# A change to a kernel

A Trainium2 kernel in raw Bass. Each change is traced through the code before it is run; then its result is given, and at the end why.

## The inputs

From the reference program:

~~~python
D_MODEL = 2048
BATCH = 1
SEQ = 256
DEPTH = 1
N_MIXERS = 2
N_META = 16
CONV_WIDTH = 31
HEAD_DIM = 64
N_HEADS = D_MODEL // HEAD_DIM
N_KV_HEADS = N_HEADS // 8
GROUP = N_HEADS // N_KV_HEADS
WINDOW = 128
BLOCK = 128
N_BUCKETS = 32
MAX_DISTANCE = 128
D_FF = ((8 * D_MODEL + 3 * 256 - 1) // (3 * 256)) * 256
QKV_WIDTH = (N_HEADS + 2 * N_KV_HEADS) * HEAD_DIM
RMS_EPS = 1e-6
LN_EPS = 1e-5
NEG_INF = -1e30
CHUNK = 64
CONV_WIDTH_2 = 1024
CONV_K = 3
SGU_WIDTH = 1024
SGU_HEADS = 8
SGU_HEAD_DIM = SGU_WIDTH // SGU_HEADS
SGU_BLOCK = 128
N_BRANCH = 2
IN_COLS = 3 * CONV_WIDTH_2 + 2 * SGU_WIDTH + N_BRANCH * D_MODEL
N_GROUPS = 4
EXPERTS_PER_GROUP = 4
N_EXPERTS = N_GROUPS * EXPERTS_PER_GROUP
TOP_K_INNER = 2
D_EXPERT = D_MODEL // 4
EPS = 1e-6
_drawn_inputs = setup_inputs
def setup_inputs(seed=0):
    out = dict(first_inputs(seed))
    for name, value in second_inputs(seed + 1).items():
        if name != "x":
            out[name + "_2"] = value
    return out
def setup_inputs(seed=0):
    import zlib
    import numpy as np
    out = dict(_drawn_inputs(seed))
    spreads = {}
    factors = {'norm_ffn_post': 3.191,
     'norm_mix_g_2': 3.529,
     'sgu_ln_g_2': 8.0,
     'sgu_ln_b_2': 29.941,
     'sgu_b_s_2': 6.987,
     'norm_ffn_g_2': 4.716,
     'b_router_group_2': 4.571,
     'b_router_expert_2': 64.0,
     'norm_final_g_2': 7.892}
    for name, (base, spread) in spreads.items():
        noise = np.random.default_rng([zlib.crc32(name.encode()), seed]).standard_normal(out[name].shape)
        drawn = base * np.exp(spread * noise) if base else spread * noise
        out[name] = jnp.asarray(drawn.astype(out[name].dtype))
    for name, factor in factors.items():
        out[name] = (out[name] * factor).astype(out[name].dtype)
    return out
~~~

## The kernel

This version passes the check below. Parts that the changes do not touch are left out, as marked.

~~~python
from contextlib import ExitStack, contextmanager
import concourse.bass as bass
from concourse import mybir
ALU = mybir.AluOpType
ACT = mybir.ActivationFunctionType
AX_X = mybir.AxisListType.X
F32 = mybir.dt.float32
F32R = mybir.dt.float32r
BF16 = mybir.dt.bfloat16
I32 = mybir.dt.int32
P = 128
PANEL = 2048
RING = 4
BANK = 512
ds = bass.ds
class Tally:
    def __init__(self, sem):
        self.sem, self.base, self.k = sem, 0, 0
    def mark(self, instruction):
        instruction.then_inc(self.sem, 1)
        self.k += 1
    def wait(self, eng, back=0):
        eng.wait_ge(self.sem, self.base + (self.k - back))
@contextmanager
def rounds(eng, count, *counted):
    before = [t.k for t, _ in counted]
    assert all(isinstance(t.base, int) and t.base == 0 for t, _ in counted)
    with eng.Fori(0, count) as i:
        for t, per in counted:
            t.base = i * per
        yield i
    for (t, per), k in zip(counted, before):
        assert t.k == k + per, (t.k - k, per)
        t.base, t.k = 0, k + per * count
# ... lines 35 to 41 left out
):
    D = x.shape[2]
    T = x.shape[1]
    META = meta_tokens.shape[0]
    TM = META + T
    KT = D // P
    TOK = T // P
    NC = D // BANK
    FF = ffn_w_down.shape[1]
    FT = FF // P
    TAPS = conv_w_dw.shape[1]
    PAD = TAPS - 1 - META
    EXT = PAD + TM
# ... lines 55 to 57 left out
    HEADS = sgu_w_s_2.shape[1]
    SBLK = sgu_w_s_2.shape[2]
    HALF = SBLK // 2
    GROUPS = w_router_group_2.shape[2]
# ... lines 62 to 68 left out
    assert T == 2 * P and D == PANEL and SW == HEADS * P and SBLK == P and PAD >= 0 and CW == SW
    A = 0
    B = A + 2 * KT
    C = B + KT
# ... lines 73 to 75 left out
    BG = CH + 2 * CT
    U = BG + CT
    GT = U + CT
    UP = GT + 2 * KT
    G = UP + 2 * CT
# ... lines 81 to 87 stand in the diff
    ctx = ExitStack()
    with ctx:
        arena_at = -(-nc.sbuf_base // 32) * 32
        def sb(name, shape, dt=F32):
            return ctx.enter_context(nc.sbuf_tensor(name, shape, dt))
        def sem(name):
            return ctx.enter_context(nc.semaphore(name))
        BIG = FT * T
        big = sb("big", [P, BIG])
        MR = 2 * KT * P + 2 * D + 2 * P + 2 * P + 2 * 2 * ET * P
        moe_r = nc.alloc_sbuf_tensor_at("moe_r", [P, MR], F32R, offset=arena_at)
        moe_f = nc.alloc_sbuf_tensor_at("moe_f", [P, BIG - MR], F32, offset=arena_at + 4 * MR)
        raw = sb("raw", [P, RING, PANEL])
        whi = sb("whi", [P, 2, PANEL], F32R)
        wlo = sb("wlo", [P, 2, PANEL], F32R)
        xT = sb("xT", [P, KT * 2 * TM], F32R)
        h = sb("h", [P, TOK, D])
        tmp = sb("tmp", [P, TOK, D])
        gB = sb("gB", [P, D])
        act = sb("act", [P, 2, 2, T], F32R)
        vT = sb("vT", [P, 6, P])
        ident = sb("ident", [P, P])
        ones = sb("ones", [P, P])
        wsT = sb("wsT", [P, HEADS, P])
        bsB = sb("bsB", [P, HEADS, P])
        wr = sb("wr", [P, KT, GROUPS + EXPERTS])
        wk = sb("wk", [P, 7 * T])
        st = sb("st", [P, 96])
# ... lines 116 to 118 left out
        ps = ctx.enter_context(nc.psum_tensor("ps", [P, 8, BANK], F32))
# ... lines 120 to 123 left out
        uext = big[:, 0:KT * EXT].rearrange("p (k c) -> p k c", k=KT)
        conv_at = KT * EXT + 32
        cv = big[:, conv_at:conv_at + KT * T].rearrange("p (k c) -> p k c", k=KT)
        stage_at = conv_at + KT * T
        vst = big[:, stage_at:stage_at + 6 * P].rearrange("p (r c) -> p r c", r=6)
        wst = big[:, stage_at + 6 * P:stage_at + 6 * P + HEADS * P].rearrange("p (r c) -> p r c", r=HEADS)
# ... lines 130 to 138 left out
        xs = wk[:, 2 * T:5 * T].rearrange("p (s c) -> p s c", s=3)
        sg = wk[:, 5 * T:7 * T].rearrange("p (s c) -> p s c", s=2)
        sgA = wk[:, 0:2 * TM].rearrange("p (s c) -> p s c", s=2)
        meanb, rstdb = wk[:, 0:T], wk[:, T:2 * T]
        xg = moe_r[:, 0:2 * KT * P].rearrange("p (o k c) -> p o k c", o=2, k=KT)
        yh = moe_r[:, 2 * KT * P:2 * KT * P + 2 * D].rearrange("p (o c) -> p o c", o=2)
        S_at = 2 * KT * P + 2 * D
# ... lines 146 to 151 left out
        tok_rows = tmp[:, 0, :]
        gsl = tmp[:, 1, 0:DE]
        hid = tmp[:, 1, DE:2 * DE]
        V_PRE, V_BIN, V_BDW, V_LG, V_LB, V_FPRE, V_MIX2 = 0, 16, 48, 64, 80, 96, 112
        V_DW = P
        V_CW2 = 5 * P
# ... lines 158 to 163 stand in the diff
        rsB = (tmp[:, 0, 0:T], big[:, pext_at + 2 * (T + 2):pext_at + 2 * (T + 2) + T])
        rs_d = tmp[:, 1, 0:T].rearrange("p (t c) -> p t c", t=TOK)
        assert pext_at + 2 * (T + 2) + T <= BIG
        usq_scr = big[:, 0:8 * BANK].rearrange("p (b c) -> p b c", b=8)
        x_d = tmp[:, 0, 0:T].rearrange("p (t c) -> p t c", t=TOK)
        meta_d = tmp[0:META, 0, T:T + META]
# ... lines 170 to 173 left out
        hi_ready = sem("hi_ready")
        lo_pool = sem("lo_pool")
# ... lines 176 to 184 left out
        gain_in = sem("gain_in")
# ... lines 186 to 189 left out
        ws_turned = sem("ws_turned")
        ws_ready = sem("ws_ready")
        ssq_ready = sem("ssq_ready")
        root_ready = sem("root_ready")
# ... lines 194 to 196 left out
        turned = sem("turned")
        xhi_ready = sem("xhi_ready")
        xlo_ready = sem("xlo_ready")
        pad_ready = sem("pad_ready")
        sig_a = sem("sig_a")
# ... lines 202 to 211 stand in the diff
        open_done = sem("open_done")
        act_hi = sem("act_hi")
        act_lo = sem("act_lo")
        tok_done = sem("tok_done")
        post_done = sem("post_done")
# ... lines 217 to 278 left out
        meta_sq = sem("meta_sq")
# ... lines 280 to 288 left out
        dve_own = sem("dve_own")
# ... lines 290 to 295 left out
        def _(sp):
# ... lines 297 to 317 left out
            taps = conv_w_dw[0].rearrange("t (k p) -> (t k) p", p=P)
# ... lines 319 to 395 left out
            extra = nc.sync.value_load(sti[0:1, 0:1], min_val=GROUPS, max_val=GROUPS + 1)
# ... lines 397 to 400 left out
            for half in range(2):
                at = half * (D // 2)
                for t, done in enumerate((fin_t0, fin_t1)):
                    sp.wait_ge(done, 2 * half + 2)
                    sp.dma_start(out[0, t * P:(t + 1) * P, at:at + D // 2], tmp[:, t, at:at + D // 2]).then_inc(out_done, 16)
            sp.wait_ge(out_done, 64)
        @block.gpsimd
        def _(pool):
            own = Tally(pool_own)
            own.mark(pool.memset(ident[:, :], 0.0))
            pool.memset(ones[:, :], 1.0).then_inc(ones_ready, 1)
            pool.memset(zrow[:, :], 0.0).then_inc(ones_ready, 1)
            own.wait(pool)
            pool.affine_select(out=ident[:, :], in_=ident[:, :], compare_op=ALU.not_equal, fill=1.0, base=0,
# ... lines 415 to 425 stand in the diff
            pool.dma_start(brow[:, GROUPS:GROUPS + EXPERTS], b_router_expert_2.to_broadcast([P, EXPERTS])).then_inc(bias_in, 16)
            pool.wait_ge(turned, 16)
            pool.dma_start(gB[0:1, :], conv_b_out).then_inc(gain_in, 16)
            pool.wait_ge(open_done, 1)
            pool.dma_start(gB[:, :], norm_mix_post.to_broadcast([P, D])).then_inc(gain_in, 16)
            def lo(n, s, added):
                pool.wait_ge(add_done, added)
                pool.wait_ge(hi_ready, n + s + 1)
                pool.tensor_tensor(wlo[:, s, :], raw[:, s, :], whi[:, s, :], ALU.subtract).then_inc(lo_pool, 1)
            lo(C, 0, 8)
            lo(C, 1, 8)
            pool.wait_ge(post_done, 8)
            pool.dma_start(gB[:, :], norm_ffn_post.to_broadcast([P, D])).then_inc(gain_in, 16)
            lo(ZV, 0, 16)
            lo(ZV, 1, 16)
            pool.wait_ge(post_done, 16)
            pool.dma_start(gB[:, 0:SW], sgu_ln_g_2.to_broadcast([P, SW])).then_inc(gain_in, 16)
            pool.dma_start(gB[:, SW:2 * SW], sgu_ln_b_2.to_broadcast([P, SW])).then_inc(gain_in, 16)
            pool.wait_ge(v_ready, 2)
            pool.dma_start(gB[:, :], norm_ffn_g_2.to_broadcast([P, D])).then_inc(gain_in, 16)
# ... lines 446 to 452 left out
            own.wait(pool)
# ... lines 454 to 458 left out
            pool.wait_ge(gain_in, 96)
            for t in range(TOK):
                for c in range(NC):
                    pool.wait_ge(add_done, 16 + t * NC + c + 1)
                    pool.tensor_tensor(tmp[:, t, c * BANK:(c + 1) * BANK], h[:, t, c * BANK:(c + 1) * BANK],
                                       gB[:, c * BANK:(c + 1) * BANK], ALU.mult).then_inc(xn_ready, 1)
            pool.wait_ge(xn_ready, 8)
            pool.dma_start(gB[:, :], norm_final_g_2.rearrange("(a d) -> a d", a=1).to_broadcast([P, D])).then_inc(gain_in, 16)
            pool.wait_ge(gain_in, 112)
            for c in range(NC):
                pool.wait_ge(fin_added, 2 * c + 2)
                pool.tensor_tensor(tmp[:, 1, c * BANK:(c + 1) * BANK], h[:, 1, c * BANK:(c + 1) * BANK],
                                   gB[:, c * BANK:(c + 1) * BANK], ALU.mult).then_inc(fin_gained, 1)
        @block.scalar
        def _(a):
            own = Tally(act_own)
            fn = nc.scalar.activation
            def hi(n, s):
# ... lines 477 to 479 left out
                fn(whi[:, s % 2, :], raw[:, s % RING, :], ACT.Copy).then_inc(hi_ready, 1)
            def expert_hi(n, s):
                a.wait_ge(whi_used, n + (s - 1 - MOE))
                a.wait_ge(lo_ready, n + (s - 1 - B))
                a.wait_ge(raw_in[s % RING], n * 4 + (16 * (s // RING) + 16))
                fn(whi[:, s % 2, :], raw[:, s % RING, :], ACT.Copy).then_inc(hi_ready, 1)
            def root(src, dst, scale, eps):
                fn(dst, src, ACT.Sqrt, bias=eps, scale=scale).then_inc(root_ready, 1)
# ... lines 488 to 492 left out
            a.dma_start(gB[0:META, :], meta_tokens).then_inc(meta_in, 16)
            for src, at in ((norm_mix_pre, V_PRE), (conv_b_in, V_BIN), (conv_b_dw, V_BDW), (conv_ln_g, V_LG),
                            (conv_ln_b, V_LB), (norm_ffn_pre, V_FPRE), (norm_mix_g_2, V_MIX2)):
                r = src.rearrange("a (k p) -> (a k) p", p=P)
                a.dma_start(vst[at:at + r.shape[0], 0, :], r).then_inc(vec_first, 16)
# ... lines 498 to 503 left out
            a.wait_ge(meta_sq, 2)
            root(st[:, SS:SS + 3], st[:, RT:RT + 3], 1.0 / D, st[:, EPS_AT:EPS_AT + 1])
            a.wait_ge(vec_ready, 1)
            for k in range(KT):
                if k == 2:
                    hi(0, 0)
                if k == 10:
                    hi(0, 1)
# ... lines 512 to 518 stand in the diff
                        a.wait_ge(glu_done, g * 2 + (m + 2 - 1))
                    hi(g * 4, s + 2)
# ... lines 521 to 548 stand in the diff
                fn(sg[:, s % 2, :], xs[:, s % 2, :], ACT.Sigmoid).then_inc(zs_ready, 1)
            def split_act(src, step, s, panel, ready=None):
                if ready is not None:
                    a.wait_ge(ready[0], ready[1])
                if panel is not None:
                    a.wait_ge(mm_done, panel - 1)
                fn(act[:, s % 2, 0, :], src, ACT.Copy).then_inc(act_hi, 1)
            def tile_of(v, j, s):
                if isinstance(j, int):
                    return v[:, j + s, :]
                return v[:, ds(j + s, 1), :].rearrange("p a c -> p (a c)")
# ... lines 560 to 577 left out
            def post(q, n):
                warm(q)
                for b in range(TOK * NC):
# ... lines 581 to 584 left out
                    fn(usq_scr[:, b, :], ps[:, b, :], ACT.Square, accum_out=st[:, SSQ + b:SSQ + b + 1]).then_inc(ssq_ready, 1)
                    if b in (NC, TOK * NC - 1):
                        u = b // NC - (b == NC)
                        a.wait_ge(var_ready, 3 + 2 * q + u + 1)
                        bias = st[:, BIAS2 + u:BIAS2 + u + 1] if q else st[:, EPS_AT:EPS_AT + 1]
# ... lines 590 to 604 left out
            def turn(count, gain, bank, n, panels):
                for k in range(KT):
# ... lines 607 to 610 left out
                    fn(xT5[:, k, 0:T], ps[:, b, k % 2 * T:k % 2 * T + T], ACT.Copy,
                       scale=vcol[:, gain + k:gain + k + 1]).then_inc(xhi_ready, 1)
# ... lines 613 to 618 left out
            def half(f, s, bank):
# ... lines 620 to 655 left out
            for b in range(4):
                fn(vscr[:, b * BANK:(b + 1) * BANK], ps[:, b, :], ACT.Square,
                   scale=st[:, RS2 + b // 2:RS2 + b // 2 + 1]).then_inc(vsq, 1)
# ... lines 659 to 747 left out
            def token_hi(q):
                for t in range(TOK):
                    a.wait_ge(xn_ready, t * NC + q + 1)
                    a.wait_ge(rscale_ready, t + 1)
                    fn(tH[:, t, q * BANK:(q + 1) * BANK], tmp[:, t, q * BANK:(q + 1) * BANK], ACT.Copy,
                       scale=st[:, RS + t:RS + t + 1]).then_inc(thi_ready, 1)
# ... lines 754 to 863 left out
        def _(v):
            own = Tally(dve_own)
            V = nc.vector
            def lo(n, s):
                v.wait_ge(hi_ready, n + (s + 1))
                V.tensor_tensor(wlo[:, s % 2, :], raw[:, s % RING, :], whi[:, s % 2, :], ALU.subtract).then_inc(lo_ready, 1)
# ... lines 870 to 874 left out
            def tile_of(t, j, s):
                if isinstance(j, int):
                    return t[:, j + s, :]
                return t[:, ds(j + s, 1), :].rearrange("p a c -> p (a c)")
            V.memset(st[:, 0:EPS_AT], 0.0).then_inc(var_ready, 1)
            V.memset(st[:, EPS_AT:EPS_AT + 1], RMS_EPS).then_inc(var_ready, 1)
            V.memset(st[:, LN_EPS_AT:LN_EPS_AT + 1], LN_EPS).then_inc(var_ready, 1)
            v.wait_ge(var_ready, 1)
            v.wait_ge(meta_in, 16)
            V.tensor_tensor(tmp[0:META, 1, :], gB[0:META, :], gB[0:META, :], ALU.mult).then_inc(meta_sq, 1)
            v.wait_ge(meta_sq, 1)
            V.reduce_sum(st[0:META, SS + 2:SS + 3], tmp[0:META, 1, :], AX_X).then_inc(meta_sq, 1)
            v.wait_ge(vec_turned, 1)
            V.tensor_copy(vT[:, 0, :], ps[:, 7, 0:P]).then_inc(vec_ready, 1)
            v.wait_ge(root_ready, 1)
            V.reciprocal(st[:, RS:RS + 3], st[:, RT:RT + 3]).then_inc(scale_ready, 1)
            v.wait_ge(scale_ready, 1)
            V.tensor_scalar(meta_d, ident[0:META, 0:META], st[0:META, RS + 2:RS + 3], None, ALU.mult).then_inc(scale_ready, 1)
            for t in range(TOK):
                V.tensor_scalar(x_d[:, t, :], ident[:, :], st[:, RS + t:RS + t + 1], None, ALU.mult).then_inc(scale_ready, 1)
            for k in range(KT):
                v.wait_ge(xhi_ready, k + 1)
                V.scalar_tensor_tensor(out=xTA[:, k, TM:2 * TM], in0=ps[:, k % 4, 0:TM],
                                       scalar=vcol[:, V_PRE + k:V_PRE + k + 1], in1=xTA[:, k, 0:TM],
                                       op0=ALU.mult, op1=ALU.subtract).then_inc(xlo_ready, 1)
            v.wait_ge(vec_turned, 2)
            V.tensor_copy(flat(vT[:, 1:5, :])[:, 0:TAPS * KT], ps[:, 7, 0:TAPS * KT])
            V.tensor_copy(vT[:, 5, 0:3 * CT + KT], ps[:, 6, 0:3 * CT + KT]).then_inc(vec_ready, 1)
            v.sem_inc(glu_done, 2)
            v.wait_ge(pad_ready, 1)
            def glu(g, m):
                v.wait_ge(sig_a, g * 2 + (m + 1))
# ... lines 907 to 961 stand in the diff
                V.tensor_tensor(t, t, sg[:, s % 2, :], ALU.mult).then_inc(u_ready, 1)
            def split_act(src, s, count):
                v.wait_ge(act_hi, count)
                V.tensor_tensor(act[:, s % 2, 1, :], src, act[:, s % 2, 0, :], ALU.subtract).then_inc(act_lo, 1)
# ... lines 966 to 973 stand in the diff
                        split_act(xs[:, s % 2, :], s, j + (S_B + s + 3))
                    if not last:
                        norm_tile(j, s + 4)
                    if not (last and s >= 2):
                        lo(j + B, s + 2)
                    if not last:
# ... lines 980 to 986 stand in the diff
                def gained(b):
                    v.wait_ge(ssq_ready, 2 + 10 * q + b + 1)
                    t, c = divmod(b, NC)
                    V.tensor_tensor(tmp[:, t, c * BANK:(c + 1) * BANK], ps[:, b, :],
                                    gB[:, c * BANK:(c + 1) * BANK], ALU.mult).then_inc(post_done, 1)
                def added(t):
                    v.wait_ge(root_ready, 2 + 4 * q + t + 1)
                    own.mark(V.reciprocal(st[:, RS + t:RS + t + 1], st[:, RT + t:RT + t + 1]))
                    own.wait(v)
                    v.wait_ge(post_done, 8 * q + NC * (t + 1))
                    for c in range(NC):
                        hc = h[:, t, c * BANK:(c + 1) * BANK]
                        V.scalar_tensor_tensor(out=hc, in0=tmp[:, t, c * BANK:(c + 1) * BANK], scalar=st[:, RS + t:RS + t + 1],
                                               in1=hc, op0=ALU.mult, op1=ALU.add).then_inc(add_done, 1)
                v.wait_ge(gain_in, gain)
# ... lines 1002 to 1011 left out
            def row_scales(q):
                for t in range(TOK):
                    v.wait_ge(root_ready, 2 + 4 * q + 2 + t + 1)
# ... lines 1015 to 1019 left out
                for t in range(TOK):
                    V.tensor_scalar(rs_d[:, t, :], ident[:, :], st[:, RS2 + t:RS2 + t + 1], None, ALU.mult).then_inc(rs_diag, 1)
            def pool_lo(count):
                v.wait_ge(lo_pool, count)
                v.sem_inc(lo_ready, 1)
# ... lines 1025 to 1058 left out
            def joined(f, s, bank, dst, scaled=None):
                v.wait_ge(feat_half, f + (s + 1))
                ins = V.tensor_tensor(dst, ps[:, bank, 0:T], t1[:, s % 2, :], ALU.add)
                if scaled is not None:
                    own.mark(ins)
                    own.wait(v)
                    ins = V.tensor_tensor(dst, dst, rsB[scaled], ALU.mult)
# ... lines 1066 to 1278 left out
            at = [0]
# ... lines 1280 to 1489 left out
            for c in range(NC):
                for t in range(TOK):
                    v.wait_ge(fin_scat, 2 * c + t + 1)
                    hc = h[:, t, c * BANK:(c + 1) * BANK]
                    V.tensor_tensor(hc, hc, ps[:, 4 * (1 - t) + c, :], ALU.add).then_inc(fin_added, 1)
# ... lines 1495 to 1499 left out
            for t in range(TOK):
                v.wait_ge(root_ready, 14 + t + 1)
                V.reciprocal(st[:, RS + t:RS + t + 1], st[:, RT + t:RT + t + 1]).then_inc(fin_scale, 1)
            v.wait_ge(fin_scale, 1)
            v.wait_ge(gain_in, 112)
# ... lines 1505 to 1509 left out
        def _(pe):
            mm = nc.tensor.matmul
            tr = nc.tensor.transpose
            pe.wait_ge(ident_ready, 1)
            pe.wait_ge(ones_ready, 2)
            def keep_busy(count, bank):
                for _ in range(count):
                    mm(ps[:, bank, 0:P], ones[:, :], ones[:, :], start=True, stop=True)
            keep_busy(46, 6)
            pe.wait_ge(vec_first, 16 * 7)
            tr(ps[:, 7, 0:P], vst[:, 0, :], ident[:, :]).then_inc(vec_turned, 1)
# ... lines 1521 to 1523 left out
            def hi_products(k, slot):
                w = whi[:, slot, k * P:(k + 1) * P]
                mm(ps[:, 4 + slot, 0:TM], w, xTA[:, k, 0:TM], start=(k == 0), stop=False)
                mm(ps[:, 4 + slot, 0:TM], w, xTA[:, k, TM:2 * TM], start=False, stop=False)
            def lo_products(slot):
                pe.wait_ge(lo_pool, slot + 1)
                for k in range(KT):
# ... lines 1531 to 1537 stand in the diff
                if k >= 4:
                    pe.wait_ge(xlo_ready, k - 3)
                if k == 0:
                    pe.wait_ge(scale_ready, 4)
                b = ps[:, k % 4, :]
                mm(b[:, 0:META], gB[0:META, k * P:(k + 1) * P], meta_d, start=True, stop=True)
# ... lines 1544 to 1546 left out
                if k == LAG:
                    pe.wait_ge(hi_ready, 1)
                if k >= LAG:
                    hi_products(k - LAG, 0)
            pe.wait_ge(hi_ready, 2)
# ... lines 1552 to 1560 left out
            for r in range(1, 6):
                rows_in = P if r < 4 else (TAPS * KT - 3 * P if r == 4 else 3 * CT + KT)
                at = ps[:, 7, (r - 1) * P:(r - 1) * P + rows_in] if r < 5 else ps[:, 6, 0:rows_in]
                i = tr(at, vst[0:rows_in, r, :], ident[0:rows_in, 0:rows_in])
            i.then_inc(vec_turned, 1)
            pe.wait_ge(vec_ready, 2)
            def a_hi_products(k, slot, bank):
# ... lines 1568 to 1580 stand in the diff
                        pe.wait_ge(glu_done, g * 2 + (s // 2 - 2 + 1 + 2))
                    pe.wait_ge(hi_ready, g * 4 + (s + 1))
                    for k in range(KT):
                        a_hi_products(k, s % 2, bank)
                    pe.wait_ge(lo_pool, g * 4 + (s + 1))
                    for k in range(KT):
# ... lines 1587 to 1638 stand in the diff
                def all_banks(part, w):
                    for t in range(TOK):
                        for c in range(NC):
                            i = mm(ps[:, t * NC + c, :], act[:, s % 2, part, t * P:(t + 1) * P],
                                   w[:, s % 2, c * BANK:(c + 1) * BANK], start=False, stop=True, skip_group_check=True)
                    return i
                all_banks(0, whi)
                pe.wait_ge(act_lo, step)
                all_banks(1, whi)
                pe.wait_ge(lo_ready, n + (s + 1 - B))
                all_banks(0, wlo).then_inc(mm_done, 1)
            def last_row_pair(n, step, between=None):
# ... lines 1651 to 1655 left out
                for s in (2, 3):
                    pe.wait_ge(hi_ready, n + (s + 1))
                    pe.wait_ge(act_hi, step + s + 1)
                    part(s, 0, whi, 0, range(NC))
                    pe.wait_ge(act_lo, step + s + 1)
                    part(s, 1, whi, 0, range(NC))
                    pe.wait_ge(lo_ready, n + (s + 1 - B))
# ... lines 1663 to 1685 left out
            def turn_rows_of(q, i, bank, halves=range(TOK)):
                for t in halves:
                    pe.wait_ge(add_done, 8 * q + NC * t + (NC if t == 0 else i // 2 + 1))
                    for k in range(2):
                        at = (2 * i + k) * P
                        ins = tr(ps[:, bank + i % 4, k * T + t * P:k * T + (t + 1) * P], h[:, t, at:at + P], ident[:, :])
# ... lines 1692 to 1702 left out
            def feature_panel(n, s, f, bank, k0=0, count=KT, part=0, width=P, arrival=None):
# ... lines 1704 to 1706 left out
                for k in range(count):
                    at = k * width + part * P
# ... lines 1709 to 1713 left out
                for k in range(count):
                    at = k * width + part * P
# ... lines 1716 to 1803 left out
            for hd in range(HEADS):
                for t in range(TOK):
                    at = (hd % 2) * T + t * P
# ... lines 1807 to 2064 left out
~~~

## The check

Each version is built for the chip and then run in the instruction-level simulator with its race detector on. The run must end, and the outputs must be finite and agree with the reference within bounds. A version can fail by a data race, a semaphore race, a deadlock, NaN or inf, wrong values, a read of memory that it has not written, or a refusal by the build. The simulator fills memory that was never written with NaN and refuses most reads of bytes that still belong to an earlier tile.

## Change 1, to the kernel above

~~~diff
--- before.py
+++ after.py
@@ -81,7 +81,9 @@
     MOE = G + KT
     JOB = 3 * PER * ET
     S_B, S_D, S_G = 0, KT, KT + FT
-    PE_TAPS, PE_TAPS_LAST = 2, TAPS // 2 - 3
+    PAIRS = KT // 2
+    POOL_LAST, PE_LAST = 4, 12
+    DVE_LAST = TAPS - POOL_LAST - PE_LAST
     F_C, F_E = 0, 2 * FT
     F_UP = F_E + (UP - CH)
     F_END = F_UP + 4 * CT
@@ -158,6 +160,17 @@
         V_FG2 = V_CW2 + 3 * CT
         vcol = vT[:, :, :].rearrange("p r c -> p (r c)")
         diag = tmp[:, :, :].rearrange("p t (k c) -> p (t k) c", c=P)
+        sum_acc = tmp[:, 1, 2 * BANK:3 * BANK]
+        sq_acc = tmp[:, 1, 3 * BANK:4 * BANK]
+        assert 2 * PE_LAST * P <= D + 2 * BANK
+        biasK = big[:, stage_at:stage_at + 2 * T].rearrange("p (m c) -> p m c", m=2)
+        sq_at = stage_at + 6 * P + HEADS * P
+        sq_buf = big[:, sq_at:sq_at + 2 * T]
+        negK = big[:, sq_at + 2 * T:sq_at + 3 * T]
+        assert sq_at + 3 * T <= BIG
+        wst_flat = big[:, stage_at + 6 * P:stage_at + 6 * P + HEADS * P]
+        prods = [wk[:, 2 * TM:2 * TM + 2 * T], wk[:, 2 * TM + 2 * T:2 * TM + 4 * T], wst_flat[:, 0:2 * T], wst_flat[:, 2 * T:4 * T]]
+        assert 2 * TM + 4 * T <= 7 * T
         SSQ, SS, RT, RS, MV, BN, SLOTW = 0, 8, 12, 16, 20, 24, 48
         EPS_AT, LN_EPS_AT, WARM = 88, 89, 90
         RS2, BIAS2 = 52, 54
@@ -202,10 +215,21 @@
         glu_done = sem("glu_done")
         diag_ready = sem("diag_ready")
         pe_taps = sem("pe_taps")
+        prod_ready = sem("prod_ready")
+        pool_conv = sem("pool_conv")
+        shift_sum = sem("shift_sum")
+        shift_ready = sem("shift_ready")
+        recentred = sem("recentred")
+        biasK_ready = sem("biasK_ready")
+        biasK_read = sem("biasK_read")
+        sq_ready = sem("sq_ready")
+        sum_added = sem("sum_added")
+        sq_added = sem("sq_added")
+        last_prod = sem("last_prod")
+        last_pool = sem("last_pool")
+        ln_var = sem("ln_var")
         conv_done = sem("conv_done")
         sums_done = sem("sums_done")
-        cent = sem("cent")
-        sq_done = sem("sq_done")
         z_ready = sem("z_ready")
         zs_ready = sem("zs_ready")
         u_ready = sem("u_ready")
@@ -415,11 +439,74 @@
                                pattern=[[-1, P]], channel_multiplier=1).then_inc(ident_ready, 1)
             pool.wait_ge(ssq_ready, 2)
             pool.memset(uext[:, :, 0:PAD], 0.0).then_inc(pad_ready, 1)
-            with pool.Fori(0, KT // 2) as r:
-                n = r * 4
-                for s in range(4):
-                    pool.wait_ge(hi_ready, n + (s + 1))
-                    pool.tensor_tensor(wlo[:, s % 2, :], raw[:, s, :], whi[:, s % 2, :], ALU.subtract).then_inc(lo_pool, 1)
+            pool.wait_ge(meta_sq, 2)
+            pool.memset(tmp[:, 1, 2 * BANK:4 * BANK], 0.0).then_inc(sum_added, 1)
+            def panel_lo(g, s):
+                pool.wait_ge(hi_ready, g * 4 + (s + 1))
+                pool.tensor_tensor(wlo[:, s % 2, :], raw[:, s, :], whi[:, s % 2, :], ALU.subtract).then_inc(lo_pool, 1)
+            def pair_of(g, back):
+                if isinstance(g, int):
+                    return cv[:, 2 * (g - back):2 * (g - back) + 2, :]
+                return cv[:, ds(g * 2 - 2 * back, 2), :]
+            def pair3(x):
+                return x.rearrange("p (m c) -> p m c", m=2)
+            def add_prod(g, back):
+                pool.wait_ge(conv_done, g * 2 + (2 - 2 * back))
+                pool.wait_ge(prod_ready, g * 2 + (2 - 2 * back))
+                x = pair_of(g, back)
+                pool.tensor_tensor(x, x, pair3(prods[0]), ALU.add).then_inc(pool_conv, 1)
+            def recentre(p):
+                pool.wait_ge(shift_ready, 1)
+                pool.wait_ge(pool_conv, p + 1)
+                x = pair_of(p, 0)
+                pool.tensor_tensor(x, x, negK.rearrange("p (a c) -> p a c", a=1).to_broadcast([P, 2, T]), ALU.add).then_inc(recentred, 1)
+            def add_sum(g, back):
+                pool.wait_ge(sum_added, g + (1 - back))
+                if isinstance(g, int) and g - back < 2:
+                    pool.wait_ge(recentred, g - back + 1)
+                else:
+                    pool.wait_ge(pool_conv, g + (1 - back))
+                pool.tensor_tensor(pair3(sum_acc), pair3(sum_acc), pair_of(g, back), ALU.add).then_inc(sum_added, 1)
+            def add_sq(g, back):
+                pool.wait_ge(sq_ready, g + (1 - back))
+                if not (isinstance(g, int) and g - back == 0):
+                    pool.wait_ge(sq_added, g - back)
+                pool.tensor_tensor(sq_acc, sq_acc, sq_buf, ALU.add).then_inc(sq_added, 1)
+            for g in range(2):
+                for s in range(4):
+                    panel_lo(g, s)
+            panel_lo(2, 0)
+            panel_lo(2, 1)
+            add_prod(2, 2)
+            panel_lo(2, 2)
+            panel_lo(2, 3)
+            panel_lo(3, 0)
+            add_prod(3, 2)
+            panel_lo(3, 1)
+            recentre(0)
+            panel_lo(3, 2)
+            recentre(1)
+            panel_lo(3, 3)
+            add_sum(3, 3)
+            add_sq(3, 3)
+            with pool.Fori(4, PAIRS) as g:
+                panel_lo(g, 0)
+                add_prod(g, 2)
+                panel_lo(g, 1)
+                add_sum(g, 3)
+                panel_lo(g, 2)
+                add_sq(g, 3)
+                panel_lo(g, 3)
+            add_sum(PAIRS, 3)
+            add_sq(PAIRS, 3)
+            add_prod(PAIRS, 2)
+            add_sum(PAIRS, 2)
+            add_sq(PAIRS, 2)
+            for i in range(1, POOL_LAST):
+                pool.wait_ge(last_prod, 2 * i + 2)
+                if i > 1:
+                    pool.wait_ge(last_pool, i - 1)
+                pool.tensor_tensor(prods[0], prods[0], prods[i], ALU.add).then_inc(last_pool, 1)
             pool.dma_start(bsB[:, :, :].rearrange("p h i -> p (h i)"),
                            sgu_b_s_2.rearrange("l h i -> l (h i)").to_broadcast([P, HEADS * SBLK])).then_inc(bs_in, 16)
             pool.dma_start(brow[:, 0:GROUPS], b_router_group_2.to_broadcast([P, GROUPS])).then_inc(bias_in, 16)
@@ -512,7 +599,38 @@
                 a.wait_ge(turned, k + 1)
                 fn(xTA[:, k, 0:TM], ps[:, k % 4, 0:TM], ACT.Copy,
                    scale=vcol[:, V_PRE + k:V_PRE + k + 1]).then_inc(xhi_ready, 1)
-            def a_group(g):
+            def pair_u(g, back, m, tap):
+                if isinstance(g, int):
+                    return uext[:, 2 * (g - back) + m, tap:tap + T]
+                return uext[:, ds(g * 2 + (m - 2 * back), 1), tap:tap + T].rearrange("p a c -> p (a c)")
+            def tap_col(g, back, m, tap):
+                return vcol[:, ds(g * 2 + (V_DW + tap * KT + m - 2 * back), 1)]
+            def pair_prod(g):
+                if not (isinstance(g, int) and g == 1):
+                    a.wait_ge(pool_conv, g - 1)
+                a.wait_ge(glu_done, g * 2 + 2)
+                for m in range(2):
+                    fn(prods[0][:, m * T:(m + 1) * T], pair_u(g, 1, m, TAPS - 1), ACT.Copy,
+                       scale=tap_col(g, 1, m, TAPS - 1)).then_inc(prod_ready, 1)
+            def pair_sq(g, back):
+                if isinstance(g, int) and g - back < 2:
+                    a.wait_ge(recentred, g - back + 1)
+                else:
+                    a.wait_ge(pool_conv, g + (1 - back))
+                if not (isinstance(g, int) and g - back == 0):
+                    a.wait_ge(sq_added, g - back)
+                x = cv[:, 2 * (g - back):2 * (g - back) + 2, :] if isinstance(g, int) else cv[:, ds(g * 2 - 2 * back, 2), :]
+                fn(sq_buf.rearrange("p (m c) -> p m c", m=2), x, ACT.Square).then_inc(sq_ready, 1)
+            def pair_bias(g):
+                if isinstance(g, int) and g == 2:
+                    a.wait_ge(shift_sum, 1)
+                    fn(negK, ps[:, 0, 0:T], ACT.Copy, scale=-1.0 / (2 * P)).then_inc(shift_ready, 1)
+                    a.wait_ge(shift_ready, 1)
+                else:
+                    a.wait_ge(biasK_read, g - 2)
+                for m in range(2):
+                    fn(biasK[:, m, :], negK, ACT.Identity, bias=vcol[:, ds(g * 2 + (V_BDW + m), 1)]).then_inc(biasK_ready, 1)
+            def a_group(g, tasks=()):
                 for s in range(4):
                     m = s // 2
                     if s % 2:
@@ -521,28 +639,55 @@
                     if s % 2:
                         fn(sgA[:, m, :], ps[:, 4 + s, 0:TM], ACT.Sigmoid,
                            bias=vcol[:, ds(g * 2 + (V_BIN + KT + m), 1)]).then_inc(sig_a, 1)
-            def diagonals(g, count):
-                a.wait_ge(pe_taps, g * 2 + 2)
+                    for task in tasks[s:s + 1]:
+                        task()
+            def nothing():
+                pass
+            def diagonals(first, count):
+                for i in range(first, first + count):
+                    m, q = divmod(i, PE_LAST)
+                    fn(diag[:, i, :], ident[:, :], ACT.Copy,
+                       scale=tap_col(PAIRS, 1, m, TAPS - PE_LAST + q)).then_inc(diag_ready, 1)
+            a_group(0)
+            a_group(1, (nothing, nothing, lambda: pair_prod(1)))
+            a_group(2, (nothing, nothing, lambda: pair_prod(2), lambda: pair_bias(2)))
+            a_group(3, (nothing, lambda: pair_bias(3), lambda: pair_prod(3), lambda: pair_sq(3, 3)))
+            def steady(g):
+                return (lambda: pair_sq(g, 3), lambda: pair_bias(g), lambda: pair_prod(g))
+            with a.Fori(4, PAIRS - 1) as g:
+                a_group(g, steady(g))
+            g = PAIRS - 1
+            per = 2 * PE_LAST // 4
+            def last_tasks(s):
+                def task():
+                    for extra in steady(g)[s:s + 1]:
+                        extra()
+                    if s < 3:
+                        diagonals(s * per, per)
+                return task
+            a_group(g, tuple(last_tasks(s) for s in range(4)))
+            diagonals(3 * per, per)
+            pair_sq(PAIRS, 3)
+            for i in range(POOL_LAST):
+                if i == 0:
+                    a.wait_ge(pool_conv, PAIRS - 1)
+                if i == 2:
+                    a.wait_ge(ws_turned, 1)
+                    for b in range(2):
+                        fn(wsT[:, 4 * b:4 * b + 4, :].rearrange("p h i -> p (h i)"), ps[:, 4 * b, :], ACT.Copy).then_inc(ws_ready, 1)
                 for m in range(2):
-                    for q in range(count):
-                        tap = TAPS - count + q
-                        fn(diag[:, m * KT + q, :], ident[:, :], ACT.Copy,
-                           scale=vcol[:, ds(g * 2 + (V_DW + tap * KT + m), 1)]).then_inc(diag_ready, 1)
-            with a.Fori(0, KT // 2 - 1) as g:
-                a_group(g)
-                diagonals(g, PE_TAPS)
-            a_group(KT // 2 - 1)
-            diagonals(KT // 2 - 1, PE_TAPS_LAST)
+                    a.wait_ge(glu_done, PAIRS * 2 + m + 1)
+                    fn(prods[i][:, m * T:(m + 1) * T], pair_u(PAIRS, 1, m, DVE_LAST + i), ACT.Copy,
+                       scale=tap_col(PAIRS, 1, m, DVE_LAST + i)).then_inc(last_prod, 1)
+            pair_sq(PAIRS, 2)
             warm(3)
-            for q in range(4):
-                a.wait_ge(cent, q + 1)
-                fn(tmp[:, q // 2, (q % 2) * 4 * T:(q % 2 + 1) * 4 * T],
-                   cv[:, 4 * q:4 * q + 4, :].rearrange("p k c -> p (k c)"), ACT.Square).then_inc(sq_done, 1)
-            a.wait_ge(ws_turned, 1)
-            for b in range(2):
-                fn(wsT[:, 4 * b:4 * b + 4, :].rearrange("p h i -> p (h i)"), ps[:, 2 + b, :], ACT.Copy).then_inc(ws_ready, 1)
-            a.wait_ge(sums_done, 2)
-            root(ps[:, 0, T:2 * T], rstdb, 1.0 / D, st[:, LN_EPS_AT:LN_EPS_AT + 1])
+            a.wait_ge(sq_added, PAIRS - 1)
+            for m in range(2):
+                a.wait_ge(conv_done, 2 * PAIRS - 1 + m)
+                fn(sq_buf[:, m * T:(m + 1) * T], cv[:, 2 * PAIRS - 2 + m, :], ACT.Square).then_inc(sq_ready, 1)
+            a.wait_ge(ln_var, 1)
+            root(rstdb, rstdb, 1.0, st[:, LN_EPS_AT:LN_EPS_AT + 1])
+            fn(st[:, WARM + 4:WARM + 5], st[:, EPS_AT:EPS_AT + 1], ACT.Sigmoid)
             def silu_tile(j, s):
                 a.wait_ge(z_ready, j + (s + 1))
                 a.wait_ge(u_ready, j + (s - 1 + 2))
@@ -907,55 +1052,81 @@
                 V.scalar_tensor_tensor(out=uext[:, ds(g * 2 + m, 1), PAD:EXT].rearrange("p a c -> p (a c)"),
                                        in0=ps[:, 4 + 2 * m, 0:TM], scalar=vcol[:, ds(g * 2 + (V_BIN + m), 1)],
                                        in1=sgA[:, m, :], op0=ALU.add, op1=ALU.mult).then_inc(glu_done, 1)
-            def conv_pair(g, taken, last=False):
-                dsts = [cv[:, ds(g * 2 + m, 1), :].rearrange("p a c -> p (a c)") for m in range(2)]
+            def conv_pair(g, b, taps, shifted=True, last=False):
+                dsts = [cv[:, ds(g * 2 + (2 * b + m), 1), :].rearrange("p a c -> p (a c)") for m in range(2)]
                 accs = [ps[:, 1, m * T:(m + 1) * T] for m in range(2)]
-                for tap in range(TAPS - taken):
+                for tap in range(taps):
                     if tap == TAPS // 2 and not last:
-                        glu(g + 1, 0)
+                        glu(g + (b + 1), 0)
                     for m in range(2):
-                        src = uext[:, ds(g * 2 + m, 1), tap:tap + T].rearrange("p a c -> p (a c)")
-                        w = vcol[:, ds(g * 2 + (V_DW + tap * KT + m), 1)]
+                        src = uext[:, ds(g * 2 + (2 * b + m), 1), tap:tap + T].rearrange("p a c -> p (a c)")
+                        w = vcol[:, ds(g * 2 + (2 * b + V_DW + tap * KT + m), 1)]
                         if tap == 0:
-                            v.wait_ge(glu_done, g * 2 + (m + 1 + 2))
-                            ins = V.tensor_scalar(accs[m], src, w, vcol[:, ds(g * 2 + (V_BDW + m), 1)], ALU.mult, ALU.add)
+                            if not (isinstance(g, int) and g + b == 0):
+                                v.wait_ge(conv_done, g * 2 + (2 * b + m - 1))
+                            v.wait_ge(glu_done, g * 2 + (2 * b + m + 1 + 2))
+                            if shifted:
+                                v.wait_ge(biasK_ready, g * 2 + (2 * b - 4 + m + 1))
+                                ins = V.scalar_tensor_tensor(out=accs[m], in0=src, scalar=w, in1=biasK[:, m, :], op0=ALU.mult, op1=ALU.add)
+                            else:
+                                ins = V.tensor_scalar(accs[m], src, w, vcol[:, ds(g * 2 + (2 * b + V_BDW + m), 1)], ALU.mult, ALU.add)
                         else:
-                            own.wait(v, 1)
-                            to = dsts[m] if tap == TAPS - taken - 1 else accs[m]
-                            ins = V.scalar_tensor_tensor(out=to, in0=src, scalar=w, in1=accs[m], op0=ALU.mult, op1=ALU.add)
+                            final = tap == taps - 1 and not last
+                            own.wait(v, 0 if final and m else 1)
+                            if final:
+                                V.scalar_tensor_tensor(out=dsts[m], in0=src, scalar=w, in1=accs[m], op0=ALU.mult, op1=ALU.add).then_inc(conv_done, 1)
+                                continue
+                            ins = V.scalar_tensor_tensor(out=accs[m], in0=src, scalar=w, in1=accs[m], op0=ALU.mult, op1=ALU.add)
                         own.mark(ins)
-                own.wait(v)
-                for m in range(2):
-                    v.wait_ge(pe_taps, g * 2 + (m + 1 + 2))
-                    V.tensor_tensor(dsts[m], dsts[m], ps[:, 2 + m, 0:T], ALU.add).then_inc(conv_done, 1)
+                    if tap == 2 and shifted and not last:
+                        v.sem_inc(biasK_read, 1)
                 if not last:
-                    glu(g + 1, 1)
+                    glu(g + (b + 1), 1)
+                else:
+                    own.wait(v)
+                    v.wait_ge(last_pool, POOL_LAST - 1)
+                    for m in range(2):
+                        own.mark(V.tensor_tensor(dsts[m], accs[m], prods[0][:, m * T:(m + 1) * T], ALU.add))
+                    for m in range(2):
+                        own.wait(v, 1 - m)
+                        v.wait_ge(pe_taps, m + 1)
+                        V.tensor_tensor(dsts[m], dsts[m], ps[:, 2 + m, 0:T], ALU.add).then_inc(conv_done, 1)
             glu(0, 0)
             glu(0, 1)
-            with rounds(v, KT // 2 - 1, (own, 2 * (TAPS - PE_TAPS))) as g:
-                conv_pair(g, PE_TAPS)
-            conv_pair(KT // 2 - 1, PE_TAPS_LAST, last=True)
+            conv_pair(0, 0, TAPS - 1, shifted=False)
+            conv_pair(0, 1, TAPS - 1, shifted=False)
+            with rounds(v, PAIRS - 3, (own, 2 * (TAPS - 2))) as g:
+                conv_pair(g, 2, TAPS - 1)
+            conv_pair(0, PAIRS - 1, DVE_LAST, last=True)
+            lo(B, 0)
             v.wait_ge(sums_done, 1)
-            own.mark(V.tensor_scalar(meanb, ps[:, 0, 0:T], 1.0 / D, None, ALU.mult))
+            own.mark(V.tensor_scalar(meanb, ps[:, 7, 0:T], 1.0 / D, None, ALU.mult))
             own.wait(v)
-            for q in range(4):
-                V.tensor_tensor(cv[:, 4 * q:4 * q + 4, :], cv[:, 4 * q:4 * q + 4, :],
-                                meanb.rearrange("p (a c) -> p a c", a=1).to_broadcast([P, 4, T]), ALU.subtract).then_inc(cent, 1)
-            lo(B, 0)
-            lo(B, 1)
+            own.mark(V.tensor_tensor(xs[:, 2, :], meanb, meanb, ALU.mult))
+            own.wait(v)
+            V.scalar_tensor_tensor(out=rstdb, in0=ps[:, 7, T:2 * T], scalar=1.0 / D, in1=xs[:, 2, :],
+                                   op0=ALU.mult, op1=ALU.subtract).then_inc(ln_var, 1)
+            def norm_mean(j, s):
+                t = xs[:, s % 2, :]
+                if not (isinstance(j, int) and j + s < 2):
+                    v.wait_ge(act_lo, j + (s - 1))
+                own.mark(V.tensor_tensor(t, tile_of(cv, j, s), meanb, ALU.subtract))
+            def norm_tile(j, s, centred=False):
+                t = xs[:, s % 2, :]
+                if not centred:
+                    norm_mean(j, s)
+                own.wait(v)
+                own.mark(V.tensor_tensor(t, t, rstdb, ALU.mult))
+                own.wait(v)
+                gcol = vcol[:, ds(j + (V_LG + s), 1)]
+                bcol = vcol[:, ds(j + (V_LB + s), 1)]
+                V.tensor_scalar(t, t, gcol, bcol, ALU.mult, ALU.add).then_inc(z_ready, 1)
+            norm_mean(0, 0)
+            norm_mean(0, 1)
             v.wait_ge(root_ready, 2)
             own.mark(V.reciprocal(rstdb, rstdb))
             own.wait(v)
             v.sem_inc(u_ready, 2)
-            def norm_tile(j, s):
-                t = xs[:, s % 2, :]
-                if not (isinstance(j, int) and j + s < 2):
-                    v.wait_ge(act_lo, j + (s - 1))
-                own.mark(V.tensor_tensor(t, tile_of(cv, j, s), rstdb, ALU.mult))
-                own.wait(v)
-                gcol = vcol[:, ds(j + (V_LG + s), 1)]
-                bcol = vcol[:, ds(j + (V_LB + s), 1)]
-                V.tensor_scalar(t, t, gcol, bcol, ALU.mult, ALU.add).then_inc(z_ready, 1)
             def silu_tile(j, s):
                 v.wait_ge(zs_ready, j + (s + 1))
                 t = xs[:, s % 2, :]
@@ -966,8 +1137,10 @@
             for s in range(4):
                 if s >= 2:
                     split_act(xs[:, s % 2, :], s, S_B + s - 1)
-                norm_tile(0, s)
+                norm_tile(0, s, centred=s < 2)
                 silu_tile(0, s)
+                if s == 1:
+                    lo(B, 1)
             def b_group(j, last=False):
                 for s in range(4):
                     if not (last and s >= 2):
@@ -980,7 +1153,7 @@
                         silu_tile(j, s + 4)
             v.wait_ge(ws_ready, 2)
             V.memset(wsT[HALF:P, :, 0:HALF], 0.0).then_inc(ws_ready, 1)
-            with rounds(v, (KT - 4) // 4, (own, 4)) as r:
+            with rounds(v, (KT - 4) // 4, (own, 8)) as r:
                 b_group(r * 4)
             b_group(KT - 4, last=True)
             def post(q, gain):
@@ -1531,7 +1704,6 @@
                     i = mm(ps[:, 4 + slot, 0:TM], wlo[:, slot, k * P:(k + 1) * P], xTA[:, k, 0:TM],
                            start=False, stop=(k == KT - 1))
                 i.then_inc(mm_done, 1)
-            pe.sem_inc(pe_taps, 2)
             LAG = 4
             pe.wait_ge(vec_ready, 1)
             for k in range(KT):
@@ -1568,13 +1740,9 @@
                 w = whi[:, slot, k * P:(k + 1) * P]
                 mm(ps[:, bank, 0:TM], w, xTA[:, k, 0:TM], start=(k == 0), stop=False)
                 mm(ps[:, bank, 0:TM], w, xTA[:, k, TM:2 * TM], start=False, stop=False)
-            def sums(first, count, bank, src):
-                for k in range(count):
-                    i = mm(ps[:, bank, 0:T], ones[:, :], src(first, k), start=False, stop=True, skip_group_check=True)
-                return i
             def open_bank(bank, width=BANK):
                 return mm(ps[:, bank, 0:width], zrow[:, 0:P], zrow[:, 0:width], start=True, stop=True)
-            def a_group(g, first=False, sums=True):
+            def a_group(g, first=False, between=None):
                 for s in range(2 if first else 0, 4):
                     bank = 4 + s
                     if not first:
@@ -1587,52 +1755,60 @@
                         i = mm(ps[:, bank, 0:TM], wlo[:, s % 2, k * P:(k + 1) * P], xTA[:, k, 0:TM],
                                start=False, stop=(k == KT - 1))
                     i.then_inc(mm_done, 1)
-                    if s == 1 and not first:
-                        conv_taps(g, -1, PE_TAPS)
-                if sums:
-                    conv_sums(g, -4)
-            def conv_taps(g, back, count):
-                pe.wait_ge(glu_done, g * 2 + (2 * back + 2 + 2))
-                if not (isinstance(g, int) and g + back == 0):
-                    pe.wait_ge(conv_done, g * 2 + 2 * back)
+                    if between and s == 2:
+                        between()
+            def shift_sums():
+                pe.wait_ge(pool_conv, 1)
                 for m in range(2):
-                    for q in range(count):
-                        tap = TAPS - count + q
-                        pe.wait_ge(diag_ready, g * (2 * PE_TAPS) + (2 * back * PE_TAPS + m * count + q + 1))
-                        src = uext[:, ds(g * 2 + (2 * back + m), 1), tap:tap + T].rearrange("p a c -> p (a c)")
-                        i = mm(ps[:, 2 + m, 0:T], diag[:, m * KT + q, :], src, start=(q == 0), stop=(q == count - 1))
-                    i.then_inc(pe_taps, 1)
-            def conv_sums(g, at):
-                pe.wait_ge(conv_done, g * 2 + (at + 2))
-                for m in range(2):
-                    src = cv[:, ds(g * 2 + (at + m), 1), :].rearrange("p a c -> p (a c)")
-                    i = mm(ps[:, 0, 0:T], ones[:, :], src, start=False, stop=True, skip_group_check=True)
-                return i
-            a_group(0, first=True, sums=False)
-            a_group(1, sums=False)
-            open_bank(0)
-            with pe.Fori(2, KT // 2) as g:
+                    i = mm(ps[:, 0, 0:T], ones[:, :], cv[:, m, :], start=(m == 0), stop=(m == 1))
+                i.then_inc(shift_sum, 1)
+            a_group(0, first=True)
+            a_group(1)
+            a_group(2, between=shift_sums)
+            with pe.Fori(3, PAIRS) as g:
                 a_group(g)
-            conv_sums(KT // 2, -4)
-            conv_taps(KT // 2, -1, PE_TAPS_LAST)
-            conv_sums(KT // 2, -2).then_inc(sums_done, 1)
             pe.wait_ge(ws_in, 16)
+            pe.wait_ge(glu_done, 2 * PAIRS + 1)
             for hd in range(HEADS):
-                t = tr(ps[:, 2 + hd // 4, (hd % 4) * P:(hd % 4 + 1) * P], wst[:, hd, :], ident[:, :])
+                t = tr(ps[:, hd // 4 * 4, (hd % 4) * P:(hd % 4 + 1) * P], wst[:, hd, :], ident[:, :])
             t.then_inc(ws_turned, 1)
-            for q in range(4):
-                pe.wait_ge(sq_done, q + 1)
-                for k in range(4):
-                    at = (q % 2) * 4 * T + k * T
-                    i = mm(ps[:, 0, T:2 * T], ones[:, :], tmp[:, q // 2, at:at + T], start=False, stop=True, skip_group_check=True)
+            for m in range(2):
+                pe.wait_ge(glu_done, 2 * PAIRS + m + 1)
+                for q in range(PE_LAST):
+                    tap = TAPS - PE_LAST + q
+                    pe.wait_ge(diag_ready, m * PE_LAST + q + 1)
+                    i = mm(ps[:, 2 + m, 0:T], diag[:, m * PE_LAST + q, :], uext[:, 2 * PAIRS - 2 + m, tap:tap + T],
+                           start=(q == 0), stop=(q == PE_LAST - 1))
+                i.then_inc(pe_taps, 1)
+            def bias_bank(bank):
+                c = bank % NC
+                return mm(ps[:, bank, :], ones[0:1, :], gB[0:1, c * BANK:(c + 1) * BANK], start=True, stop=True)
+            def column_sum(half, src):
+                return mm(ps[:, 7, half * T:(half + 1) * T], ones[:, :], src, start=False, stop=True, skip_group_check=True)
+            pe.wait_ge(gain_in, 16)
+            pe.wait_ge(ws_ready, 2)
+            for bank in (0, 4, 5, 6):
+                bias_bank(bank)
+            open_bank(7)
+            pe.wait_ge(sum_added, PAIRS)
+            pe.wait_ge(sq_added, PAIRS - 1)
+            for m in range(2):
+                column_sum(0, sum_acc[:, m * T:(m + 1) * T])
+                column_sum(1, sq_acc[:, m * T:(m + 1) * T])
+            for m in range(2):
+                pe.wait_ge(conv_done, 2 * PAIRS - 1 + m)
+                column_sum(0, cv[:, 2 * PAIRS - 2 + m, :])
+            bias_bank(1)
+            for m in range(2):
+                pe.wait_ge(sq_ready, PAIRS + m)
+                i = column_sum(1, sq_buf[:, m * T:(m + 1) * T])
             i.then_inc(sums_done, 1)
-            pe.wait_ge(gain_in, 16)
-            pe.wait_ge(root_ready, 2)
-            pe.wait_ge(glu_done, KT + 2)
-            for t in range(TOK):
-                for c in range(NC):
-                    i = mm(ps[:, t * NC + c, :], ones[0:1, :], gB[0:1, c * BANK:(c + 1) * BANK], start=True, stop=True)
-            i.then_inc(open_done, 1)
+            bias_bank(2)
+            bias_bank(3)
+            pe.wait_ge(ln_var, 1)
+            for _ in range(14):
+                mm(ps[:, 7, 0:P], ones[:, :], ones[:, :], start=True, stop=True)
+            bias_bank(7).then_inc(open_done, 1)
             def row_panel(n, s, step):
                 pe.wait_ge(hi_ready, n + (s + 1))
                 pe.wait_ge(act_hi, step)
~~~

### Trace

1. Hunks in order.
 - Constants: PAIRS=8, POOL_LAST=4, PE_LAST=12, DVE_LAST=31-16=15.
 - Buffers: sum_acc and sq_acc in tmp[:,1,1024:2048]; biasK on the vst rows; sq_buf and negK after wst; prods in wk and wst.
 - Semaphores: thirteen added, cent and sq_done removed.
 - Pool: the Fori over panels becomes peeled groups plus Fori(4,8), with add_prod, recentre, add_sum, add_sq and a last-pair reduction.
 - ScalarE: product, square and bias tasks; 24 diagonals; the last products; wsT copies from banks 0 and 4; root on rstdb.
 - VectorE: conv_pair with a shifted bias, variance from E[x²]-mean², norm_tile with a mean subtraction, rounds count 8.
 - TensorE: shift_sums into bank 0, ws transposes into banks 0 and 4, taps into banks 2 and 3, sums in bank 7, bias banks interleaved.

2. Space. TM=272, PAD=14, EXT=286. conv_at=16*286+32=4608 and stage_at=4608+4096=8704. vst takes 768 to 9472, wst takes 1024 to 10496, sq_buf takes 512 to 11008, negK takes 256 to 11264. D_FF=((16384+767)//768)*256=22*256=5632, so FT=44 and BIG=11264. The assertion `sq_at + 3 * T <= BIG` holds with equality. In wk, 2*TM+4*T=544+1024=1568, at most 1792. diag uses 24*128=3072 columns, exactly D+2*BANK, so sum_acc starting at 3072 is disjoint. No SBUF tensor is added.

3. Is tmp[:,1,1024:2048] free for the pool memset? It waits `meta_sq, 2`, so DVE's meta square has been written and reduced. ssq_ready 2 was waited before. x_d and meta_d lie in tmp[:,0]. The x squares are in left-out lines, but `ssq_ready, 2` closes them if they signal there.

4. biasK and the vst rows. biasK covers stage_at to +512, vst rows 0..3. Its first write is pair_bias(2), after shift_sum. On PE, shift_sum follows `vec_turned` 2 in program order, and matmuls complete in order, so the transposes have read vst. The prods[2..3] area is wst_flat; `if i == 2: a.wait_ge(ws_turned, 1)` orders its overwrite after the transposes. Closed.

5. Pool and hi lag. hi(g*4, s+2) in group g writes whi and presumably waits on earlier use. ScalarE in a_group(1) at s=3 has no extra task, and s=2 runs pair_prod(1): wait glu_done 4. DVE emits an initial increment of 2, glu(0,0), glu(0,1) giving 4. Fine. It writes prods[0] for pair 0, prod_ready 2.
 Pool add_prod(2,2): conv_done 2*2-2=2, prod_ready 2. DVE conv_pair(0,0) calls glu(1,0) at tap 15, needing sig_a 3, that is ScalarE group 1 s=1, which precedes pair_prod(1). Then it finishes.
 glu(1,1) needs sig_a 4, ScalarE group 1 s=3. PE group 1 needs lo_pool up to 8, supplied by Pool before add_prod. Closed.

6. Group 2. ScalarE pair_prod(2) sits after the s=2 hi and waits pool_conv 1. Pool reaches add_prod(2,2) after panel_lo(2,1), needing hi_ready 10, issued as hi(4,2..5) in group 1. conv_done 2 comes from DVE. pool_conv 1 follows. pair_prod(2) waits glu_done 6, that is 2+4, met by glu(1,1). At s=3, hi, sigmoid, then pair_bias(2): shift_sum from PE after its s=2 product. PE's s=2 needs lo_pool 11, Pool panel_lo(2,2) after add_prod. Closed. DVE conv_pair(0,1) has unshifted bias and glu(2,0) at tap 15, requiring sig_a 5 at group 2 s=1: present. glu(2,1) requires sig_a 6, issued before pair_bias(2).

7. Does DVE's bank 1 collide? accs are bank 1 and DVE only; PE uses bank 0 in shift_sums, 4 to 7 for panels. ScalarE reads bank 0 after shift_sum. Prologue warm banks are before. Closed.

8. Group 3. DVE pair 2 tap 0 waits `conv_done, 2b+m-1`, with b=2: 3, 4; both are supplied by conv_pair(0,1). biasK_ready for b=2, m=0 is 1. ScalarE pair_bias(3) waits biasK_read 1, incremented by DVE at tap 2 of pair 2. `v.sem_inc(biasK_read, 1)` follows tap-2 issue; has the tap-0 instruction finished reading biasK? At tap 2, m=1, `own.wait(v, 1)` awaits the tap 1, m=1 mark or later, which depends on tap 0. Closed.
 pair_prod(3) waits pool_conv 2. Pool add_prod(3,2) follows panel_lo(3,0), hi_ready 13, issued in group 2. It needs conv_done 4 and prod_ready 4. Good. pair_sq(3,3) waits recentred 1, in Pool after panel_lo(3,1), hi_ready 14 issued in group 2 s=3. Good.
 glu(3,0) is at tap 15 of pair 2, needing sig_a 7 in group 3 s=1, and PE s=1 lo_pool 14. Closed.

9. First Fori trip, g=4. ScalarE pair_sq(4,3) waits pool_conv 2, not recentred 2. The guard `isinstance(g, int) and g - back < 2` fails for the Fori value. ScalarE then also waits `sq_added, g - back` = 1. Pool issues add_sq(3,3) after recentre(1), and panel_lo(3,3) lies between them. Is this the missing ordering? An increment from add_sq stands behind recentre(1) on the Pool queue; a completed instruction needs every core to finish its share, and each core takes its instructions in order. So pair 1 is recentred. Pool's own add_sum(4,3) waits sum_added 2, from add_sum(3,3), also after recentre(1). Closed.

10. Queues at g=4. Pool add_prod(4,2) needs conv_done 6 (pair 2, whose glu(3,·) has its sigmoids from group 3) and prod_ready 6 from pair_prod(3). pair_bias(4) needs biasK_read 2 from pair 3 tap 2, whose biasK_ready 4 came from pair_bias(3). pair_prod(4) needs pool_conv 3. add_sq(4,3) needs sq_ready 2, issued at s=0. No cycle.

11. Marks. A shifted pair marks 29 taps times 2 = 58 = 2*(TAPS-2). At the final tap m=0 is unmarked, so m=1 uses back 0, which is the previous tap's m=1. Correct. rounds covers pairs 2..6, and the last call covers pair 7.

12. Last pair. Taps 0..14 on DVE, 15..18 as prods, 19..30 on PE: 31 in all. Diagonals are 4*6=24, matching diag_ready m*12+q+1. ScalarE waits pool_conv 7; Pool gives it at add_prod(8,2), needing prod_ready 14 (seven pair_prods) and conv_done 14. Pool's add_sq(8,2) needs sq_ready 7 from pair_sq(8,2), issued after the product loop. Does that loop wait on Pool again? Only on pool_conv, ws_turned and glu_done. PE gives ws_turned after glu_done 17, before any Pool wait. Pool then reduces with last_pool reaching 3 = POOL_LAST-1. No cycle.

13. Totals. sum_added = 1 memset + 7 pairs = 8, sq_added = 7, sq_ready = 7, then 8 and 9. conv_done reaches 14, then 15 and 16. All match PE's waits. DVE's last adds wait `own.wait(v, 1 - m)` for their own destination.

14. Banks at the end. Banks 0 and 4 are reused for bias after `ws_ready, 2`. Banks 4 to 7 are past glu_done 18. Bank 1 is written after conv_done 16, which follows both acc reads; banks 2 and 3 likewise. Bank 7 is zeroed and its bits set by open_bank; both halves then accumulate with start=False. The 14 filler matmuls wait ln_var, after DVE's two reads; ScalarE's root now reads SBUF. open_done follows bias_bank(7), and gB is rewritten only after it.

15. Values. Pairs 0 and 1 get negK from recentre, and pairs 2..7 get bias+negK through biasK. All channels carry one shift per token, so mean and E[x²]-mean² agree and the centred value is unchanged. The shift keeps the cancellation small. norm_mean uses the shifted mean on shifted cv. Correct.

16. wk reuse. xs[0] and xs[1] span 512:1024, over prods[0] at 544:1056. The writes follow DVE's waited read of prods[0] and last_pool 3. xs[:,2] at 1024:1280 touches prods[1], whose reader is Pool, also closed. meanb and rstdb lie over sgA, past glu_done 18. norm_tile now marks twice, four tiles per group, giving 8 as declared. act_lo j+s-1 frees the xs slot.

17. lo(B,0) moved earlier: hi_ready B+1 is needed. The hi wait lines are left out; slot 0 of whi must already be released by panel 30's product for that hi to be correct, and its index is unchanged. lo(B,1) comes after two silu tiles and before the first split. PE's first row panel needs only lo(B,0) besides act. The count order is kept. The Sigmoid warm writes st column 94, inside 96.

18. Operand legality: Pool touches only SBUF; DVE's new instructions take one PSUM tensor at most; the ACT operands are fp32 with [P,1] scale or bias. Nothing is refused on the printed lines.

19. No fault was found. The riskiest access is the square of pair 1 in the first Fori trip, without an explicit recentred wait; `a.wait_ge(sq_added, g - back)` closes it through Pool's queue. Residual risk is in left-out users of wk and the tail of big. The forecast is a pass.

Verdict before the run: it passes the check (chance of passing: 80 in 100).

### Result

The version passed the check. It also gave the right result on a Trainium2 chip.

## Why change 1 passed

A near version failed with a data race:

~~~text
RaceCondition: Single-core race (core 0)
WRITE(ps) without proper synchronization with prior op READ(ps) which is DVE instruction #90, but this WRITE is only synchronized with DVE instructions through #89.
Prior Instruction I-3536 : DVE TensorScalarPtr wait:S[dve_own]>=57 out=[dt.float32@big_set+4608:[[11264, 128], [1, 256]]] in=[dt.float32@big_set+29:[[11264, 128], [1, 256]], dt.float32@vT_set+592:[[768, 128], [1, 1]], dt.float32@ps_set+512:[[4096, 128], [1, 256]]] op0=AluOpType.mult reverse0=False op1=AluOpType.add reverse1=False apply_transpose=False is_tensor_scalar_addr=False is_scalar_tensor_tensor=True is_tensor_tensor_scan=False negate_second_output=False  update:S[conv_done]++1
[cut]
~~~

From that version to this one:

~~~diff
--- before.py
+++ after.py
@@ -1063,4 +1063,6 @@
                         w = vcol[:, ds(g * 2 + (2 * b + V_DW + tap * KT + m), 1)]
                         if tap == 0:
+                            if not (isinstance(g, int) and g + b == 0):
+                                v.wait_ge(conv_done, g * 2 + (2 * b + m - 1))
                             v.wait_ge(glu_done, g * 2 + (2 * b + m + 1 + 2))
                             if shifted:
~~~

The easiest place to break was the reuse of the two PSUM accumulators in bank 1, `accs = [ps[:, 1, m * T:(m + 1) * T] for m in range(2)]`. Every pair uses the same two. A pair's final tap reads `accs[m]` and signals only `conv_done`, not `own`, so no `own.wait` ahead of the next pair's tap 0 covers that read. The next pair's tap 0 overwrites the accumulator.

The line that holds is `v.wait_ge(conv_done, g * 2 + (2 * b + m - 1))`. For pair p it asks for 2p-1 and 2p, exactly the previous pair's two final taps; pair 1 waits for 1 and 2, pair 7 for 13 and 14. Pair 0 needs none.

The near version lacks only these two lines. Its prior instruction I-3536 is pair 0's final tap, m=0: it reads `big_set+29` (tap 29), weight `vT_set+592` (128+29*16) and `ps_set+512` (bank 1), waits `dve_own` 57, and updates `conv_done`. The message leaves the writer unnamed; likely it is pair 1's tap 0. It was synchronized only through #89, one short of #90.

The deciding rule comes from the message: order on the DVE queue does not count as synchronization, even for a write after a read. The Vector page of the Trainium skill measures the related read-after-write case as unsafe without a semaphore.

The trace in hindsight. The forecast was right. The deciding wait appears in step 8, "Pair 2 tap 0 waits `conv_done, 2b+m-1`", with correct values 3 and 4, but only as a check that they can be met. Step 7 closed bank 1 with "DVE only", which considers other engines and not the previous pair's unmarked final read. Step 11 saw that the final tap is unmarked and checked only the count and m=1's own wait. Step 19 therefore named another access as riskiest. Step 3 rested partly on left-out lines behind `ssq_ready`, and step 17 on the left-out hi wait; the pass settles for the checker that neither failed, as well as step 19's doubt about left-out users of wk and the tail of big.

To carry over. When an accumulator's last reader is moved from one semaphore to another, check that a wait or an explicit drain ahead of the next writer of that accumulator, on the same DVE queue too, covers that reader; here it is a wait on the new semaphore with the count of exactly that reader.
